# A change to a kernel

A Trainium2 kernel in raw Bass. Each change is traced through the code before it is run; then its result is given, and at the end why.

## The inputs

From the reference program:

~~~python
D_MODEL = 1024
BATCH = 1
SEQ = 512
DEPTH = 2
GRID_W = 64
CTX_LEN = 256
EPS = 1e-6
F_GROUPS = 4
F_GROUP_DIM = D_MODEL // 16
F_WIDTH = F_GROUPS * F_GROUP_DIM
M_HEADS = 4
M_HEAD_DIM = 3 * D_MODEL // 32
M_WIDTH = M_HEADS * M_HEAD_DIM
M_CHUNK = 64
K_CONV = 5
A_HEADS = 4
A_NOPE = 64
A_ROPE = 32
A_V = 3 * D_MODEL // 32
A_WIDTH = A_HEADS * A_V
Q_LORA = D_MODEL // 4
KV_LORA = D_MODEL // 8
Q_BLOCK = 128
ROPE_THETA = 10000.0
MLP_HIDDEN = 4 * D_MODEL
IN_WIDTHS = (F_WIDTH, M_WIDTH, M_WIDTH, M_WIDTH, M_WIDTH, 4 * M_HEADS, Q_LORA, KV_LORA, A_ROPE)
IN_WIDTH = F_WIDTH + 4 * M_WIDTH + 4 * M_HEADS + Q_LORA + KV_LORA + A_ROPE
MIX_WIDTH = F_WIDTH + M_WIDTH + A_WIDTH
HEAD_DIM = 64
A_Q_HEADS = 8
A_KV_HEADS = 2
B_GROUPS = ((128, 1), (512, 4), (2048, 16))
B_HEADS = 4
N_B = len(B_GROUPS)
D_FF = 4 * D_MODEL
A_Q_W = A_Q_HEADS * HEAD_DIM
A_KV_W = A_KV_HEADS * HEAD_DIM
B_W = B_HEADS * HEAD_DIM
IN_W = sum(IN_SIZES)
_drawn_inputs = setup_inputs
def setup_inputs(seed=0):
    out = dict(first_inputs(seed))
    for name, value in second_inputs(seed + 1).items():
        if name != "x":
            out[name + "_2"] = value
    return out
def setup_inputs(seed=0):
    import zlib
    import numpy as np
    out = dict(_drawn_inputs(seed))
    spreads = {}
    factors = {'g_norm1': 8.0,
     'g_norm2': 4.667,
     'g_mlstm': 8.0,
     'g_q_norm': 8.0,
     'g_kv_norm': 8.0,
     'g_final': 3.007,
     'g_mix_2': 4.308,
     'q_norm_a_2': 8.0,
     'k_norm_a_2': 8.0,
     'q_norm_b_2': 8.0,
     'k_norm_b_2': 8.0}
    for name, (base, spread) in spreads.items():
        noise = np.random.default_rng([zlib.crc32(name.encode()), seed]).standard_normal(out[name].shape)
        drawn = base * np.exp(spread * noise) if base else spread * noise
        out[name] = __import__('jax').numpy.asarray(drawn.astype(out[name].dtype))
    for name, factor in factors.items():
        out[name] = (out[name] * factor).astype(out[name].dtype)
    return out
~~~

## The kernel

This version passes the check below. Parts that the changes do not touch are left out, as marked.

~~~python
from contextlib import ExitStack, contextmanager
import concourse.bass as bass
from concourse import mybir
P = 128
D = 1024
KC = D // P
S = 512
C = 256
T_ALL = S + C
NT = S // P
NTC = T_ALL // P
EPS = 1e-6
MH, MD = 4, 96
NOPE, ROPE, AV = 64, 32, 96
# ... lines 15 to 24 left out
MODT = 24
MASK_COLS = 2 * 448 + 2 * P
MOD_FIRST, MOD_RING = 6, 3
MOD_EARLY, MOD_NORM, MOD_FOLD = 14, 4, 6
# ... lines 29 to 45 left out
    def next(self, key, k=1):
        self.count[key] = self.count.get(key, 0) + k
        return self._value(key)
# ... lines 49 to 70 left out
def program(nc, io, per_pass):
    with ExitStack() as ctx:
        def sb(name, shape, dt=F32):
            return ctx.enter_context(nc.sbuf_tensor(name, shape, dt))
        def sem(name):
            return ctx.enter_context(nc.semaphore(name))
        x = sb("x", [P, KC, T_ALL])
        h_hi = sb("h_hi", [P, KC, T_ALL], F32R)
        h_lo = sb("h_lo", [P, KC, T_ALL], F32R)
        u_hi = sb("u_hi", [P, 4, T_ALL], F32R)
        u_lo = sb("u_lo", [P, 4, T_ALL], F32R)
# ... lines 82 to 85 left out
        ident = sb("ident", [P, P])
# ... lines 87 to 95 left out
        pp = [ctx.enter_context(nc.psum_tensor(f"pair{i}", [P, PAIR_COLS], F32)) for i in range(4)]
        H32, U32 = h_hi[:].bitcast(F32), u_hi[:].bitcast(F32)
        def six(v):
            return v.rearrange("p a b -> p (a b)").rearrange("p (a b) -> p a b", b=S)
        u6_hi, u6_lo, U632 = six(u_hi[:]), six(u_lo[:]), six(U32)
# ... lines 101 to 115 left out
        job_act = sem("job_for_act")
        job_dve = sem("job_for_dve")
        pair_free = [sem(f"pair_free{i}") for i in range(4)]
# ... lines 119 to 121 left out
        own_dve = sem("own_dve")
# ... lines 123 to 141 left out
        sq_free = sem("square_free")
        rope_done = sem("rope_done")
        pv_done = sem("pv_done")
        num_free = sem("num_free")
        mla_ready = sem("mla_head_split")
        mla_scores = sem("mla_scores_for_max")
        mla_shift = sem("mla_shift_ready")
# ... lines 149 to 154 stand in the diff
        x_done = sem("x_chunk_final")
        h_ready = sem("h_chunk_ready")
        gates_in = sem("gates_in_sbuf")
        last_sq = sem("last_square")
        mod_folded = sem("mod_folded")
        fold_done = sem("first_fold_done")
        fold_used = sem("first_fold_used")
# ... lines 162 to 192 left out
        f_v = area(1536, NTC, 512)
# ... lines 194 to 198 left out
        ac = area(768, NTC, 36)
        emc = area(984, NTC, 36)
        va = area(1200, NTC, MH, MD + 1)
        G0 = 1200 + NTC * MH * (MD + 1)
# ... lines 203 to 215 left out
        hh0 = area(HH0, NTC, MD)
        hh1 = area(HH0 + 576, NTC, MD)
        hsq = area(HH0 + 1152, NTC, MD)
# ... lines 219 to 229 left out
        a_va = area(A0, NTC, MH, P)
        a_p = [area(A0 + NTC * MH * P + i * T_ALL, T_ALL) for i in range(3)]
        a_t1 = area(A0 + NTC * MH * P + 3 * T_ALL, S)
        a_t2 = area(A0 + NTC * MH * P + 3 * T_ALL + S, S)
        a_sum = area(A0 + NTC * MH * P + 3 * T_ALL + 2 * S, T_ALL, parts=96)
        a_q = [a_sq[:, i, :] for i in range(2)]
        a_kn = [a_r[0:64, :], a_acc[0:64, :]]
        a_y = a_acc[0:96, :]
# ... lines 238 to 244 stand in the diff
        b_cos = area(2 * P, S)
        b_sin = area(2 * P + S, S)
        B0 = 2 * P + 2 * S
        g_qh, g_ql = u6_hi[:, 0:4, :], u6_lo[:, 0:4, :]
        g_kh, g_kl = u6_hi[:, 4, :], u6_lo[:, 4, :]
        g_nm, g_sel = u6_hi[:, 5, :], u6_lo[:, 5, 0:P]
# ... lines 251 to 286 left out
        def gqa_halves(j):
            out = []
            for kv in range(2):
                r, m = slice(64 * kv, 64 * kv + 64), slice(64 * kv, 64 * kv + 8)
                out.append(([(g_qh[r, j, :], g_kh[r, :]), (g_ql[r, j, :], g_kh[r, :]), (g_qh[r, j, :], g_kl[r, :])],
                            (g_nm[m, :], g_sel[m, 64 * kv + 2 * j + kv:64 * kv + 2 * j + kv + 1]
                             .to_broadcast([8, P]))))
# ... lines 294 to 309 left out
        def dil_mask(n):
            at, k = ((0, 448), (448, 448), (896, P), (896 + P, P))[n]
            m = d_mask[:, at:at + k].unsqueeze(1)
            return m.to_broadcast([P, 2, k]) if n < 2 else m.unsqueeze(1).to_broadcast([P, 2, NT, P])
# ... lines 314 to 329 left out
        def decay_parts(j, d, ctx_q):
            cols, diag = spans(j, d, ctx_q)
            out = []
            for lo, hi in cols:
# ... lines 334 to 376 left out
        def _(pe):
# ... lines 378 to 399 left out
            def feature_job(w, kc, rows, c0, m, width, rhs, n, p, signal, k_wait=None):
                take_pair(p)
                for k in range(kc):
                    if k_wait:
                        k_wait(k)
                    for i, (a, b) in enumerate(passes(w, rhs)):
# ... lines 406 to 410 left out
            def first_jobs(w, outs, n, signals):
                for k in range(KC):
                    h_wait(k)
                    for c, out in enumerate(outs):
                        for i, (a, b) in enumerate(passes(w, H)):
# ... lines 416 to 426 left out
            U, H = (u_hi, u_lo), (h_hi, h_lo)
            def token_job(w, c0, m, width, toks, p, signal):
                take_pair(p)
                for at, tok in toks:
                    for k in range(KC):
                        for i, (a, b) in enumerate(passes(H, w)):
                            mm = pe.matmul(pp[p][:, at:at + m], a[:, k, tok], b[:, k * width + c0:k * width + c0 + m],
# ... lines 434 to 441 left out
            def first_mod():
                pe.wait_ge(dve_pe, t.next(dve_pe))
                rows = (pp[0], pp[1], pp[0], pp[2])
                def folded(f):
                    pe.wait_ge(fold_done, f + 1)
                    for c in range(2):
                        for v in range(2):
                            at = S + (MODT - MOD_FOLD + f) * 4 + c * 2 + v
                            mm = pe.matmul(pp[3][:, at:at + 1], fold_first[f % 2][:, v, c * P:(c + 1) * P], ones[:, 0:1],
# ... lines 451 to 468 left out
            def turn(g, rows, blocks):
                pe.wait_ge(rows_in, t.next(rows_in))
                for c in range(blocks):
                    at = S + 16 * g + 2 * c
                    mm = pe.transpose(pp[3][:, at:at + 2], rows[:, c * P:(c + 1) * P], ident[0:2, 0:2])
                mm.then_inc(rows_turned, 1)
            def norm(n):
# ... lines 476 to 481 left out
                mm.then_inc(job_act, 1)
# ... lines 483 to 501 left out
            def first_down(w, n):
                def part(c, ks):
                    for k in ks:
                        if c == 0:
                            pe.wait_ge(hid_lo, t.next(hid_lo) + 2)
                        for i, (a, b) in enumerate(passes(w, U)):
# ... lines 508 to 516 left out
            def mlp_group(n, layer, i, first_group):
                for half in range(2):
                    w = tile()
                    if first_group and half == 0:
                        take_pair(0)
                        take_pair(1)
                        first_jobs(w, (pp[0], pp[1]), n, (job_act, tile_used))
                        continue
                    for c in range(2):
                        feature_job(w, KC, P, c * P, P, 256, H, n, (2 * half + c) % 3, tile_used if c else job_act)
# ... lines 527 to 542 left out
            def fourier(n):
# ... lines 544 to 546 left out
                first_jobs(w, (pp[0], pp[1]), n, (job_act, tile_used))
# ... lines 548 to 560 left out
                for c in range(2):
                    cols = [slice(c * 256 + a * P, c * 256 + (a + 1) * P) for a in range(2)]
                    parts = [(pp[c][:, 0:S], f_v[:, i, cols[a]], f_c[:, a, i, :], i + a == 0, i == NT - 1 and a == 1)
                             for i in range(NT) for a in range(2)]
                    if n > S:
                        parts += [(pp[c][:, S:n], f_v[:, NT + i, cols[a]], f_cc[:, a, i, :], i + a == 0, i + a == 2)
                                  for i in range(2) for a in range(2)]
                    plain_job(c, parts, job_act)
                out_proj(2, P, n, 1, 8, 1024)
            def mlstm(n):
# ... lines 571 to 574 left out
                for v in range(2):
                    w = tile()
                    for i in range(3):
                        toks = [(a * 192, slice((2 * i + a) * P, (2 * i + a + 1) * P)) for a in range(2)]
                        token_job(w, 0, 192, 192, toks, 1 - (3 * v + i) % 2, tile_used if i == 2 else job_act)
                pe.wait_ge(dve_pe, t.next(dve_pe))
                for p, src in ((0, gi), (1, ga)):
                    take_pair(p)
                    for i in range(NTC):
                        mm = pe.transpose(pp[p][:, i * 36:(i + 1) * 36], src[:, i * P:(i + 1) * P], ident[0:36, 0:36])
                    mm.then_inc(job_dve if p == 0 else job_act, 1)
                barrier()
                def project():
                    w = tile()
                    feature_job(w, KC, P, 0, MD, 192, H, n, 0, job_act)
                    feature_job(w, KC, P, MD, MD, 192, H, T_ALL, 1, tile_used)
                def turn_output(p):
# ... lines 592 to 594 left out
                    for i in range(n // P):
                        mm = pe.transpose(pp[p][0:MD, i * P:(i + 1) * P], hh0[:, i, :], ident[:])
                    mm.then_inc(job_dve, 1)
                project()
                for h in range(MH):
# ... lines 600 to 616 left out
                    for j in range(NTC):
                        if j + 1 < NTC:
# ... lines 619 to 621 left out
                        for d in range(2):
                            pe.wait_ge(weighted, t.next(weighted))
                            for lo, hi in spans(j, d, ctx_q)[0]:
                                for at in range(lo, hi, P):
                                    i = at // P
                                    col = i * 97 if i < NT else S + (i - NT) * 97
                                    first = j == i == 0 or j == i == NT
                                    mm = pe.matmul(pp[2 + d][:, col:col + 97], wgt[d][j % 2][:, at:at + P],
                                                   va[:, j, h, :], start=first, stop=j == NTC - 1,
# ... lines 631 to 634 left out
                feature_job(w, KC, P, 0, P, 256, H, n, 0, job_act)
# ... lines 636 to 639 left out
            def mla(n):
                w = tile()
                feature_job(w, KC, P, 0, P, 256, H, T_ALL, 3, job_act)
# ... lines 643 to 654 left out
                plain_job(1, [(pp[1][:, a:b], ones[:], a_acc[:, a:b], True, True) for a, b in segments(n)], job_act)
                pair_read(3)
                plain_job(2, [(pp[2][:, a:b], ones[:], a_ks[:, a:b], True, True) for a, b in segments(T_ALL)], job_act)
                out()
                out()
                def queries(h, p):
                    plain_job(p, [(pp[p][:, a:b], a_hw[:, (2 * h + k) * P:(2 * h + k + 1) * P], a_cq[:, k, a:b],
                                   k == 0, k == 1) for k in range(2) for a, b in segments(n)], job_act)
                def keys(i, p):
                    at = 2 * MH * P + i * P
                    plain_job(p, [(pp[p][:, a:b], a_hw[:, at:at + P], a_ckv[:, a:b], True, True)
                                  for a, b in segments(T_ALL)], job_act)
                def values(i, p):
                    at = 2 * MH * P + MH * NOPE
                    plain_job(p, [(pp[p][:, a * S:a * S + MH * AV], a_ckv[:, (2 * i + a) * P:(2 * i + a + 1) * P],
                                   a_hw[:, at:at + MH * AV], True, True) for a in range(2)], job_act)
                def three(a, b):
                    return ((a[0], b[0]), (a[1], b[0]), (a[0], b[1]))
                def maxima(h, part):
                    if part == 0:
                        pe.wait_ge(mla_ready, t.next(mla_ready))
                    for i in range(2 * part, min(2 * part + 2, n // P)):
                        p = 2 + i % 2
                        take_pair(p)
                        for m, (q, k) in enumerate(three((q_hi[h], q_lo[h]), (k_hi[h], k_lo[h]))):
                            for a, b in ([(0, S), (S, T_ALL)] if i < NT else [(S, T_ALL)]):
                                mm = pe.matmul(pp[p][:, a:b], q[:, i * P:(i + 1) * P], k[:, a:b],
                                               start=(m == 0), stop=(m == 2))
                        mm.then_inc(mla_scores, 1)
                def by_key(s):
# ... lines 685 to 698 stand in the diff
                    p = 2 + h % 2
                    pair_read(s % 2)
                    if c == 0:
                        take_pair(p)
                    for a, b in segments(S if c < NT else n):
                        mm = pe.matmul(pp[p][:, a:b], a_va[:, c, h, :], a_p[s % 3][:, a:b],
                                       start=(c == (NT if a else 0)), stop=(c == NTC - 1))
# ... lines 706 to 731 left out
                values(2, 1)
                maxima(3, 0)
                out()
                maxima(3, 1)
                maxima(3, 2)
                pair_read(2)
                pair_read(3)
# ... lines 739 to 745 stand in the diff
                    if s:
                        outputs(s - 1)
                w = tile()
                def part(c, heads):
                    for h in heads:
                        for i, (a, b) in enumerate(passes(w, U)):
                            for lo, hi in segments(n):
# ... lines 753 to 768 left out
            def bank_product(w, c0, width, slot, signal, k_wait=None):
                take_pair(slot)
                for k in range(KC):
                    if k_wait:
                        k_wait(k)
                    for i, (a, b) in enumerate(passes(w, H)):
# ... lines 775 to 777 left out
            def bank_rope(slot, sq, qg):
                pair_read(slot)
                take_pair(2)
                pe.matmul(bank(2), b_blk, sq, start=True, stop=True).then_inc(job_act, 1)
                take_pair(3)
                pe.matmul(bank(3), b_perm, qg, start=True, stop=True).then_inc(job_dve, 1)
            def gqa():
                for p in range(4):
                    pair_read(p)
                def by_feature(w, ks):
                    if 0 in ks:
                        take_pair(1)
                    for k in ks:
                        for n, (a, b) in enumerate(passes(w, H)):
# ... lines 792 to 794 left out
                def turned():
                    take_pair(1)
                    for c in range(NT):
                        mm = pe.transpose(bank(1)[:, c * P:(c + 1) * P], g_vt[:, c * P:(c + 1) * P], ident[:])
                    mm.then_inc(job_act, 1)
# ... lines 800 to 836 left out
                first_jobs(tile(), (bank(0), bank(1)), S, (job_act, tile_used))
# ... lines 838 to 840 left out
                bank_product(w, 0, 256, 0, job_act)
# ... lines 842 to 848 left out
                bank_product(w, 0, 256, 0, job_act)
# ... lines 850 to 863 left out
                for i in range(NT):
                    mm = pe.transpose(bank(2)[0:8, i * P:(i + 1) * P], g_mx[:, i, :], ident[:])
# ... lines 866 to 871 left out
                bank_product(w, 0, 256, 0, job_act)
                outputs(4 * NT - 1)
                bank_product(w, P, 256, 1, tile_used)
            def dilated():
# ... lines 876 to 882 left out
                def scores(n, b, by_key):
                    g = max(n - 1, 0)
                    hi = [dil_part(u6_hi, h_hi, g, a) for a in range(2)]
# ... lines 886 to 889 left out
                    for at, width, c, w in dil_blocks(n):
                        for fixed, window in ((hi[0], hi[1]), (lo[0], hi[1]), (hi[0], lo[1])):
                            for hh in range(2):
                                rows = slice(64 * hh, 64 * hh + 64)
                                mm = pe.matmul(dil_unit(b)[:, hh, at:at + width], dil_block(fixed, n, c)[rows],
# ... lines 895 to 903 left out
                def turn(b):
                    pe.wait_ge(dl_max, t.next(dl_max))
                    take_unit(b)
                    for a in range(2):
                        for c in range(NT):
                            mm = pe.transpose(dil_unit(b)[0:2, a, c * P:(c + 1) * P], d_mx[a][:, c, :], ident[:])
# ... lines 910 to 913 left out
                def shifted(n, b):
                    if n == 0:
                        pe.wait_ge(dl_shift, t.next(dl_shift))
                    parts = [(at, width, d_nat[:, w]) for at, width, _, w in dil_blocks(n)] if n < 2 else [(0, S, d_res)]
                    for at, width, shift in parts:
                        for hh in range(2):
                            rows = slice(64 * hh, 64 * hh + 2)
                            mm = pe.matmul(dil_unit(b)[:, hh, at:at + width],
                                           ident[rows, 65 * hh:65 * hh + 1].to_broadcast([2, P]),
# ... lines 923 to 927 left out
                def outputs(pr, n):
# ... lines 929 to 931 left out
                    for i, (at, width, c, w) in enumerate(dil_blocks(n)):
                        for hh in range(2):
# ... lines 934 to 936 left out
                            mm = pe.matmul(out, v, d_p[(4 * pr + n) % 3][:, hh, at:at + width],
                                           start=(n == i == 0), stop=(n == 3), skip_group_check=True)
                    mm.then_inc(dl_used, 1)
                def values(w, i):
                    take_pair(i)
                    for a in range(2):
                        tok = slice((2 * i + a) * P, (2 * i + a + 1) * P)
                        for k in range(KC):
                            for n, (x_, w_) in enumerate(passes(H, w)):
# ... lines 946 to 948 left out
                    mm.then_inc(tile_used if i else job_act, 1)
                def turned(c):
                    take_pair(c)
                    for r in range(NT):
                        mm = pe.transpose(bank(c)[:, r * P:(r + 1) * P], d_vt[c][:, r * P:(r + 1) * P], ident[:])
                    mm.then_inc(job_act, 1)
                for pr in range(2):
                    if pr:
                        w = tile()
                        bank_product(w, 0, 256, 0, job_act)
                        outputs(0, 3)
                    for i in range(6):
                        if pr + i and i + 1 < 6:
                            if i % 2:
                                w = tile()
                            bank_product(w, (i + 1) % 2 * P, 256, (i + 1) % 2, job_act if i % 2 else tile_used)
                        bank_rope(i % 2, r_sq[i % 2], r_qg[i % 2])
                    if pr == 0:
# ... lines 967 to 975 left out
                        bank_product(w, 0, 256, 0, job_act)
# ... lines 977 to 983 left out
                        bank_product(w, 0, 256, 0, job_act)
# ... lines 985 to 992 left out
                    else:
# ... lines 994 to 996 left out
                        bank_product(w, 0, 256, 0, job_act)
# ... lines 998 to 1003 left out
                        bank_product(w, 0, 256, 0, job_act)
# ... lines 1005 to 1014 left out
            def gates():
                for i in range(2, 8):
                    w = tile()
                    for c in range(2):
                        bank_product(w, c * P, 256, (2 * i + c + 2) % 4, tile_used if c else job_act)
# ... lines 1020 to 1062 left out
        def _(act):
# ... lines 1064 to 1071 left out
            def finish(ins, *signals):
                ins.then_inc(own_act, 1)
                act.wait_ge(own_act, t.next(own_act))
                for s in signals:
                    act.sem_inc(s, 1)
# ... lines 1077 to 1082 left out
            def job(last=False):
                if last:
                    act.wait_ge(tile_used, t.now("split", 1))
                else:
                    act.wait_ge(job_act, t.next(job_act))
            def rsqrt_mean(out, psum, width, p, to=act_dve):
                finish(act.activation(out, psum, ACT.Ln, bias=eps[0:out.shape[0], 0:1], scale=1.0 / width),
                       *([pair_free[p]] if p is not None else []))
                act.activation(out, out, ACT.Exp, scale=-0.5).then_inc(to, 1)
# ... lines 1092 to 1097 left out
            def first_mod():
# ... lines 1099 to 1102 left out
                act.activation(cact[:], cvec, ACT.Exp, scale=-1.0).then_inc(act_dve, 1)
# ... lines 1104 to 1135 left out
            def norm(n, which=None, fresh=False, early=None):
# ... lines 1137 to 1146 left out
                finish(act.activation(n_r[:, 0:n], pp[0][:, 0:n], ACT.Ln, bias=eps[:, 0:1], scale=1.0 / D), pair_free[0])
                act.activation(n_r[:, 0:n], n_r[:, 0:n], ACT.Exp, scale=-0.5).then_inc(act_dve, 1)
                for j in range(KC):
                    act.wait_ge(dve_act, t.next(dve_act))
                    for s, (a, b) in enumerate(segments(n)):
                        ins = act.activation(h_hi[:, j, a:b], n_t[j % 4][:, a:b], ACT.Identity,
                                             bias=mod[:, 24 * which + j, s:s + 1])
                    ins.then_inc(act_dve, 1)
            def mlp(n, layer):
# ... lines 1156 to 1158 left out
                def group(i, last):
# ... lines 1160 to 1162 left out
                    for half in range(2):
                        split()
                        for c in range(2):
# ... lines 1166 to 1169 left out
                            act.activation(u_hi[:, 2 * half + c, 0:n], m_r[c][:, 0:n], ACT.Square).then_inc(hid_hi, 1)
# ... lines 1171 to 1189 left out
            def fourier(n):
# ... lines 1191 to 1194 left out
                for c in range(2):
                    job()
                    act.activation(u_hi[:, c, 0:n], pp[c][:, 0:n], ACT.Copy).then_inc(act_dve, 1)
                split()
            def mlstm(n):
# ... lines 1200 to 1209 left out
                finish(act.activation(ga, ga, ACT.Exp, scale=-1.0))
# ... lines 1211 to 1220 left out
                act.activation(emc.rearrange("p a b -> p (a b)"), pp[1][:, 0:NTC * 36], ACT.Exp).then_inc(pair_free[1], 1)
# ... lines 1222 to 1238 left out
                def output(h):
                    act.wait_ge(dve_act, t.next(dve_act))
                    act.activation(u_hi[0:MD, h, 0:n], yf[:, 0:n], ACT.Copy).then_inc(act_dve, 1)
                def spread(h):
                    for d in range(2):
                        row = 32 * d + h
                        act.dma_start(negm_b[d], io["rows"][row:row + 1, :].to_broadcast([P, T_ALL])).then_inc(negm_in, 16)
# ... lines 1246 to 1251 left out
                for h in range(MH):
# ... lines 1253 to 1270 left out
                    for j in range(NTC):
# ... lines 1272 to 1276 left out
                        for d in range(2):
# ... lines 1278 to 1281 left out
                            if j == NTC - 1 and d:
# ... lines 1283 to 1296 left out
            def mla(n, layer):
# ... lines 1298 to 1307 left out
                act.activation(a_ks, a_ckv, ACT.Square).then_inc(pair_free[3], 1)
                split()
                job()
                rsqrt_mean(a_r[:, 0:n], pp[1][:, 0:n], 256, 1)
                job()
                rsqrt_mean(a_ks, pp[2][:, 0:T_ALL], 128, 2)
                act.wait_ge(dve_act, t.next(dve_act))
# ... lines 1315 to 1320 stand in the diff
                def keys(i):
                    job()
                    act.activation(k_hi[2 * i][0:64], pp[1][0:64, 0:T_ALL], ACT.Copy)
                    finish(act.activation(a_kn[i], pp[1][64:128, 0:T_ALL], ACT.Copy), act_dve)
                    act.activation(k_hi[2 * i + 1][0:64], a_kn[i], ACT.Copy).then_inc(act_dve, 1)
                def high_q(h):
                    act.wait_ge(dve_act, t.next(dve_act))
                    act.activation(q_hi[h][:, 0:n], a_q[h % 2][0:96, 0:n], ACT.Copy).then_inc(act_dve, 1)
# ... lines 1329 to 1334 left out
                def sums(h):
                    act.wait_ge(mla_used, t.now("mla_base") + NTC * (h + 1) + 3)
# ... lines 1337 to 1339 left out
                def high(h):
                    act.wait_ge(dve_act, t.next(dve_act))
                    act.activation(u_hi[0:96, h, 0:n], a_y[:, 0:n], ACT.Copy).then_inc(act_dve, 1)
# ... lines 1343 to 1346 left out
                queries(1)
                high_q(1)
                queries(2)
                high_q(2)
                keys(1)
                queries(3)
                values(0, 1)
# ... lines 1354 to 1362 stand in the diff
                    act.wait_ge(mla_used, t.next(mla_used))
                    k = S if c < NT else n
                    act.activation(a_p[s % 3][:, 0:k], pp[s % 2][:, 0:k], ACT.Exp, scale=96 ** -0.5)\
                       .then_inc(pair_free[s % 2], 1)
                    if c == 0 and h:
                        sums(h - 1)
                    if c == 4 and h:
# ... lines 1370 to 1372 left out
                t.next("mla_base", MH * NTC)
# ... lines 1374 to 1377 left out
            def rope_scaled(slot, col, qg, sq):
                act.wait_ge(rope_done, t.next(rope_done))
                act.activation(qg, bank(slot), ACT.Copy, scale=prm[:, col:col + 1]).then_inc(act_pool, 1)
# ... lines 1381 to 1384 left out
            def gqa():
                act.dma_start(arena[:, 0:B0], io["brope"][0]).then_inc(const_in["gqa"], 16)
                act.activation(g_sel, ident[:], ACT.Copy)
# ... lines 1388 to 1414 left out
                act.activation(g_nm[0:8, :], bank(2)[0:8, :], ACT.Copy, scale=-1.0)
                act.activation(g_nm[64:72, :], bank(2)[0:8, :], ACT.Copy, scale=-1.0).then_inc(maxt_sb, 1)
# ... lines 1417 to 1424 left out
                for s in range(4 * NT):
                    act.wait_ge(st_ready, t.next(st_ready))
                    act.wait_ge(st_used, t.next(st_used))
                    act.activation(g_p[s % 3].rearrange("p a b -> p (a b)"), pp[s % 2][:], ACT.Exp, scale=64 ** -0.5)\
# ... lines 1429 to 1437 left out
            def dilated():
# ... lines 1439 to 1464 left out
                def probs(pr, n, b):
# ... lines 1466 to 1468 left out
                    finish(act.activation(d_p[(4 * pr + n) % 3][:, :, 0:k], dil_unit(b)[:, :, 0:k], ACT.Exp,
                                          scale=64 ** -0.5),
# ... lines 1471 to 1525 left out
            def gates():
# ... lines 1527 to 1537 left out
                for i in range(4):
                    split()
                    for c in range(2):
                        act.wait_ge(dve_act, t.next(dve_act))
                        act.activation(h_hi[:, 2 * i + c, 0:S], mx_f[2 * c], ACT.Copy).then_inc(act_dve, 1)
# ... lines 1543 to 1548 left out
            act.dma_start(ident[:], io["ident"]).then_inc(const_in["start"], 16)
# ... lines 1550 to 1573 left out
        def _(dve):
# ... lines 1575 to 1589 left out
            def finish(ins, *signals):
                ins.then_inc(own_dve, 1)
                dve.wait_ge(own_dve, t.next(own_dve))
                for s in signals:
                    dve.sem_inc(s, 1)
# ... lines 1595 to 1601 left out
            def job(last=False):
                if last:
                    dve.wait_ge(tile_used, t.now("split", 1))
                else:
                    dve.wait_ge(job_dve, t.next(job_dve))
            def heard(k=1):
                dve.wait_ge(act_dve, t.next(act_dve, k))
            def residual(j, n, p, which, squares=False):
                for s, (a, b) in enumerate(segments(n)):
                    ins = dve.scalar_tensor_tensor(x[:, j, a:b], pp[p][:, a:b], mod[:, 16 + 24 * which + j, s:s + 1],
                                                   x[:, j, a:b], ALU.mult, ALU.add)
# ... lines 1613 to 1676 left out
            def set_half(which, col):
                at = 24 * which
# ... lines 1679 to 1688 left out
            def norm(n, which=None, fresh=False):
# ... lines 1690 to 1694 left out
                if which is None:
                    for j in range(KC):
                        finish(dve.scalar_tensor_tensor(x[:, j, 0:n], x[:, j, 0:n], gfin[:, j:j + 1], n_r[:, 0:n],
                                                        ALU.mult, ALU.mult), x_done)
                    return
                def scaled(j):
                    if j >= 4:
                        dve.wait_ge(h_ready, t.now(h_ready) - (KC - j + 3))
                    for s, (a, b) in enumerate(segments(n)):
                        ins = dve.scalar_tensor_tensor(n_t[j % 4][:, a:b], x[:, j, a:b], gain[:, which, j, s:s + 1],
                                                       n_r[:, a:b], ALU.mult, ALU.mult)
                    ins.then_inc(dve_act, 1)
                def low(j):
                    heard()
                    for s, (a, b) in enumerate(segments(n)):
# ... lines 1710 to 1720 left out
            def mlp(n, layer):
# ... lines 1722 to 1725 left out
                def group(last):
                    for half in range(2):
                        split()
                        for c in range(2):
# ... lines 1730 to 1733 left out
                            dve.tensor_tensor(u_lo[:, 2 * half + c, 0:n], m_f[c][:, 0:n], U32[:, 2 * half + c, 0:n],
# ... lines 1735 to 1748 left out
            def fourier(n):
# ... lines 1750 to 1757 left out
                for c in range(2):
                    heard()
                    dve.tensor_tensor(u_lo[:, c, 0:n], pp[c][:, 0:n], U32[:, c, 0:n], ALU.subtract)\
                       .then_inc(pair_free[c], 1)
                out_proj(n, 1, 8)
            def mlstm(n):
# ... lines 1764 to 1778 left out
                finish(dve.tensor_tensor_scan(gb, gones, gf, 0.0, ALU.mult, ALU.add))
                finish(dve.tensor_tensor(gp, gp, gb, ALU.subtract))
                finish(dve.tensor_tensor_scan(gf, gp, gp, 0.0, ALU.max, ALU.max))
                dve.scalar_tensor_tensor(gb, gb, -1.0, gf, ALU.mult, ALU.subtract)
                finish(dve.tensor_scalar(gf, gf, -1.0, None, ALU.mult))
# ... lines 1784 to 1791 left out
                dve.tensor_copy(ac.rearrange("p a b -> p (a b)"), pp[0][:, 0:NTC * 36]).then_inc(pair_free[0], 1)
                barrier()
                dve.wait_ge(pool_dve, t.next(pool_dve))
                def normalise(h):
                    groups = [(0, NT, 0)] + ([(NT, NTC, S)] if ctx_q else [])
                    for d in range(2):
                        row = 32 * d + h
                        out = (hh0, hh1)[d]
                        def num(lo, hi, at):
                            return pp[2 + d][:, at:at + (hi - lo) * 97].rearrange("p (a b) -> p a b", b=97)
                        for lo, hi, at in groups:
                            ins = dve.tensor_copy(c_den[:, lo:hi], num(lo, hi, at)[:, :, 96])
                        finish(ins)
                        finish(dve.tensor_tensor(c_mx[:, 0:nt], c_den[:, 0:nt], emc[:, 0:nt, row], ALU.max))
                        finish(dve.scalar_tensor_tensor(c_mx[:, 0:nt], c_den[:, 0:nt], -1.0, c_mx[:, 0:nt],
                                                        ALU.mult, ALU.max))
                        finish(dve.reciprocal(c_rd[d][:, 0:nt], c_mx[:, 0:nt]))
                        for lo, hi, at in groups:
                            ins = dve.tensor_tensor(out[:, lo:hi, :], num(lo, hi, at)[:, :, 0:96],
                                                    c_rd[d][:, lo:hi].unsqueeze(2).to_broadcast([P, hi - lo, MD]),
                                                    ALU.mult)
# ... lines 1813 to 1817 left out
                    dve.tensor_tensor(hh0[:, 0:nt, :], hh0[:, 0:nt, :],
                                      c_rr[:, 0:nt].unsqueeze(2).to_broadcast([P, nt, MD]), ALU.mult).then_inc(dve_pe, 1)
                def output(h):
                    p, free = (1, pair_free[1]) if h == MH - 1 else (2, num_free)
                    job()
                    finish(dve.scalar_tensor_tensor(yf[:, 0:n], pp[p][0:MD, 0:n], prm[0:MD, PGM + h:PGM + h + 1],
                                                    og[:, 0:n], ALU.mult, ALU.mult), free, dve_act)
                    heard()
                    finish(dve.tensor_tensor(u_lo[0:MD, h, 0:n], yf[:, 0:n], U32[0:MD, h, 0:n], ALU.subtract),
                           *([dve_pe] if h == MH - 1 else []))
                def convolve(h, a):
                    lo = 0 if a or ctx_q else 258
                    out = co[a][:, lo:770]
                    for k in range(5):
                        w = prm[0:MD, PCONV + (a * MH + h) * 5 + k:PCONV + (a * MH + h) * 5 + k + 1]
                        if k == 0:
                            ins = dve.tensor_scalar(out, pad[a][:, lo:770], w, None, ALU.mult)
                        else:
                            ins = dve.scalar_tensor_tensor(out, pad[a][:, lo + k:770 + k], w, out, ALU.mult, ALU.add)
                        finish(ins, *([dve_act] if k == 4 else []))
                def silu(a):
                    heard()
                    lo = 0 if a or ctx_q else 258
                    finish(dve.scalar_tensor_tensor(co[a][:, lo:770], co[a][:, lo:770], MD ** -0.5 if a == 0 else 1.0,
                                                    ce[a][:, lo:770], ALU.mult, ALU.mult),
# ... lines 1843 to 1845 left out
                for h in range(MH):
# ... lines 1847 to 1863 left out
                    for j in range(NTC):
                        job()
                        dve.wait_ge(pv_done, t.next(pv_done))
                        for d in range(2):
                            cols, _ = spans(j, d, ctx_q)
                            heard()
                            for lo, hi in cols:
                                ins = dve.tensor_tensor(wgt[d][j % 2][:, lo:hi], pp[S_PAIR[j]][:, lo:hi],
                                                        dec[d][j % 2][:, lo:hi], ALU.mult)
# ... lines 1873 to 1882 left out
            def mla(n):
# ... lines 1884 to 1891 left out
                dve.tensor_tensor(a_t1[R, :], pp[0][R, 0:S], a_cos[R, :], ALU.mult)
                finish(dve.tensor_tensor(a_t2[R, :], pp[0][X, 0:S], a_sin[X, :], ALU.mult), pair_free[0])
                finish(dve.tensor_tensor(a_kr[R, 0:S], a_t1[R, :], a_t2[R, :], ALU.add), dve_act)
                heard()
                for c in range(2):
                    ins = dve.scalar_tensor_tensor(a_cq[:, c, 0:n], a_cq[:, c, 0:n], prm[:, PGQ + c:PGQ + c + 1],
                                                   a_r[:, 0:n], ALU.mult, ALU.mult)
                ins.then_inc(dve_pe, 1)
                heard()
                finish(dve.scalar_tensor_tensor(a_ckv, a_ckv, prm[:, PGKV:PGKV + 1], a_ks, ALU.mult, ALU.mult), dve_pe)
                def queries(h):
                    heard()
                    q = a_q[h % 2]
                    dve.tensor_tensor(a_t1[R, :], q[R, 0:S], a_cos[R, :], ALU.mult)
                    finish(dve.tensor_tensor(a_t2[R, :], q[X, 0:S], a_sin[X, :], ALU.mult))
                    finish(dve.tensor_tensor(q[R, 0:S], a_t1[R, :], a_t2[R, :], ALU.add), dve_act)
                def low_q(h):
                    heard()
                    finish(dve.tensor_tensor(q_lo[h][:, 0:n], a_q[h % 2][0:96, 0:n], q_32[h][:, 0:n], ALU.subtract),
                           dve_act, *([mla_ready] if h else []))
                def keys(i):
                    heard()
                    finish(dve.tensor_tensor(k_lo[2 * i][0:64], pp[1][0:64, 0:T_ALL], k_32[2 * i][0:64], ALU.subtract),
                           pair_free[1])
                    heard()
                    finish(dve.tensor_tensor(k_lo[2 * i + 1][0:64], a_kn[i], k_32[2 * i + 1][0:64], ALU.subtract))
# ... lines 1918 to 1951 left out
                queries(3)
                maxima(2, 0)
                low_q(3)
                out(6)
                maxima(2, 1)
                maxima(2, 2)
                maxima(3, 0)
# ... lines 1959 to 1964 stand in the diff
                    finish(dve.tensor_tensor(a_y[:, 0:n], pp[2 + h % 2][0:96, 0:n], a_sum[:, 0:n], ALU.mult),
                           pair_free[2 + h % 2], dve_act)
                    heard()
                    finish(dve.tensor_tensor(u_lo[0:96, h, 0:n], a_y[:, 0:n], U32[0:96, h, 0:n], ALU.subtract), mla_y)
                j = 0
                for _ in range(2):
                    split()
# ... lines 1972 to 1975 left out
            def bank_rope(tm, qc, root, hi, lo, source, back):
                job()
                finish(dve.tensor_tensor(tm, bank(3), b_sin, ALU.mult), pair_free[3])
# ... lines 1979 to 1981 left out
                finish(dve.tensor_tensor(tm, tm, root, ALU.mult))
                finish(dve.tensor_copy(hi, source))
                finish(dve.tensor_tensor(lo, source, back, ALU.subtract), rope_done)
            def gqa():
# ... lines 1986 to 2008 left out
                for j in range(4):
# ... lines 2010 to 2014 left out
                    dve.tensor_tensor(y[0:64, :], bank(4 + 2 * (j % 2))[0:64, :], g_sum[0:64, :], ALU.mult)
                    finish(dve.tensor_tensor(y[64:128, :], bank(5 + 2 * (j % 2))[64:128, :], g_sum[64:128, :], ALU.mult),
# ... lines 2017 to 2019 left out
            def dilated():
                def rope(i):
                    g, a = i // 2, i % 2
                    hi, back, lo = (dil_part(t6, th, g, a) for t6, th in ((u6_hi, h_hi), (U632, H32), (u6_lo, h_lo)))
# ... lines 2024 to 2033 left out
                def maxima(n, b):
                    finish(masked(n, b))
                    if n < 2:
                        for at, width, c, _ in dil_blocks(n):
                            ins = dve.tensor_reduce(d_mx[0][:, c, :], dil_unit(b)[:, :, at:at + width], AX.X, ALU.max)
# ... lines 2039 to 2041 left out
                def merged():
                    finish(dve.tensor_tensor(d_mx[1], d_mx[1], d_mx[2], ALU.max))
                    finish(dve.tensor_scalar(mxg[:, 0:16], mxg[:, 0:16], -1.0, None, ALU.mult), dl_max)
# ... lines 2045 to 2054 left out
                def scaled(pr):
                    heard()
                    finish(dve.reciprocal(d_sum, d_sum))
                    dve.tensor_tensor(d_y[pr][0:64], halves(bank(6)[0:64, :]), d_sum[0:64], ALU.mult)
                    finish(dve.tensor_tensor(d_y[pr][64:128], halves(bank(7)[64:128, :]), d_sum[64:128], ALU.mult),
# ... lines 2060 to 2104 left out
            def gates():
# ... lines 2106 to 2109 left out
                for i in range(4):
                    split()
                    for c in range(2):
# ... lines 2113 to 2115 left out
                        dve.tensor_tensor(a, pp[c][:, 0:S], gate[0][:, j, :], ALU.mult)
                        finish(dve.tensor_tensor(b, pp[c][:, S:2 * S], gate[1][:, j, :], ALU.mult), pair_free[c])
# ... lines 2118 to 2147 left out
        def _(pool):
# ... lines 2149 to 2157 left out
            def mlp(n, layer):
                def group():
                    for i in range(4):
                        pool.wait_ge(hid_hi, t.next(hid_hi))
                        pool.wait_ge(hid_lo, t.next(hid_lo))
                        pool.tensor_tensor(m_f[i % 2][:, 0:n], m_r[i % 2][:, 0:n], m_r[i % 2][:, 0:n], ALU.mult)\
# ... lines 2164 to 2168 left out
            def mlstm(n):
# ... lines 2170 to 2178 left out
                for h in range(MH):
                    pool.wait_ge(negm_in, t.next(negm_in, 32))
                    pool.wait_ge(dve_pool, t.next(dve_pool))
                    for j in range(NTC):
# ... lines 2183 to 2192 left out
            def mla():
# ... lines 2194 to 2197 left out
                for h in range(MH):
                    pool.wait_ge(own_pool, t.next(own_pool))
                    ins = pool.tensor_tensor(k_lo[h][R], a_kr[R, :], k_32[h][R], ALU.subtract)
                    ins.then_inc(own_pool if h < MH - 1 else pool_dve, 1)
            def rope_cos(part, qg, qc):
                for i in part:
                    pool.wait_ge(act_pool, t.next(act_pool))
                    pool.wait_ge(rope_done, t.next(rope_done))
                    pool.tensor_tensor(qc[i % 2], qg[i % 2], b_cos, ALU.mult).then_inc(pool_dve, 1)
# ... lines 2207 to 2231 left out
def _w_tile(w, cols=None, rows=P):
# ... lines 2233 to 2361 left out
def _pack(a):
# ... lines 2363 to 2366 left out
    def cols(v):
# ... lines 2368 to 2408 left out
    out.update(prm=prm, cv=np.ascontiguousarray(cv.transpose(1, 0, 2, 3).reshape(P, -1)), modw=modw, headw=headw)
# ... lines 2410 to 2428 left out
~~~

## The check

Each version is built for the chip and then run in the instruction-level simulator with its race detector on. The run must end, and the outputs must be finite and agree with the reference within bounds. A version can fail by a data race, a semaphore race, a deadlock, NaN or inf, wrong values, a read of memory that it has not written, or a refusal by the build. The simulator fills memory that was never written with NaN and refuses most reads of bytes that still belong to an earlier tile.

## Change 1, to the kernel above

~~~diff
--- before.py
+++ after.py
@@ -149,6 +149,7 @@
         mla_by_key = sem("mla_scores_by_key")
         mla_used = sem("mla_probs_used")
         mla_y = sem("mla_output_split")
+        mla_turned = sem("mla_maxima_turned")
         head_w = sem("head_weights_in")
         out_done = sem("out_done")
         x_in = sem("x_in")
@@ -238,7 +239,8 @@
         a_kr, a_ks = a_p[0], a_p[1]
         q_hi, q_lo, q_32 = ([v[0:96, h, :] for h in range(MH)] for v in (h_hi, h_lo, H32))
         k_hi, k_lo, k_32 = ([v[0:96, MH + h, :] for h in range(MH)] for v in (h_hi, h_lo, H32))
-        a_shift, a_sel = u_lo[0:MH, 3, :], u_hi[0:MH, 3, 0:P]
+        a_shift, a_sel = ([v[96:96 + MH, at + h, :] for h in range(MH)] for v, at in ((h_hi, 0), (h_hi, MH)))
+        q_ext, k_ext = ([h_hi[0:96 + MH, at + h, :] for h in range(MH)] for at in (0, MH))
         a_mx = mxg[:, 0:NTC * MH].rearrange("p (a b) -> p a b", b=MH)
         b_perm = area(0, P)
         b_blk = area(P, P)
@@ -685,14 +687,12 @@
                     h, c = s // NTC, s % NTC
                     take_pair(s % 2)
                     cols = segments(S if c < NT else n)
-                    for m, (k, q) in enumerate(three((k_hi[h], k_lo[h]), (q_hi[h], q_lo[h]))):
+                    for m, (k, q) in enumerate(((k_hi[h], q_lo[h]), (k_lo[h], q_hi[h]), (k_ext[h], q_ext[h]))):
+                        if m == 2 and s % (2 * NTC) == 0:
+                            pe.wait_ge(mla_shift, t.next(mla_shift))
                         for a, b in cols:
-                            pe.matmul(pp[s % 2][:, a:b], k[:, c * P:(c + 1) * P], q[:, a:b], start=(m == 0), stop=False)
-                    if s == 0:
-                        pe.wait_ge(mla_shift, t.next(mla_shift))
-                    for a, b in cols:
-                        mm = pe.matmul(pp[s % 2][:, a:b], a_sel[:, h:h + 1].to_broadcast([MH, P]), a_shift[:, a:b],
-                                       start=False, stop=True)
+                            mm = pe.matmul(pp[s % 2][:, a:b], k[:, c * P:(c + 1) * P], q[:, a:b], start=(m == 0),
+                                           stop=(m == 2))
                     mm.then_inc(mla_by_key, 1)
                 def outputs(s):
                     h, c = s // NTC, s % NTC
@@ -739,7 +739,7 @@
                 take_pair(2)
                 for i in range(n // P):
                     mm = pe.transpose(pp[2][0:MH, i * P:(i + 1) * P], a_mx[:, i, :], ident[:])
-                mm.then_inc(job_act, 1)
+                mm.then_inc(mla_turned, 1)
                 for s in range(MH * NTC + 1):
                     if s < MH * NTC:
                         by_key(s)
@@ -1315,6 +1315,8 @@
                 for h in range(MH):
                     ins = act.activation(k_hi[h][64:96], a_kr[64:96, :], ACT.Copy)
                 ins.then_inc(act_pool, 1)
+                for h in range(MH):
+                    act.activation(a_sel[h], ident[0:MH, h:h + 1].to_broadcast([MH, T_ALL]), ACT.Copy)
                 def queries(h):
                     job()
                     finish(act.activation(a_q[h % 2][:, 0:n], pp[1][:, 0:n], ACT.Copy), pair_free[1], act_dve)
@@ -1354,9 +1356,10 @@
                 high_q(3)
                 values(1, 0)
                 values(2, 1)
-                job()
-                act.activation(a_sel, ident[0:MH, :], ACT.Copy)
-                finish(act.activation(a_shift[:, 0:n], pp[2][0:MH, 0:n], ACT.Copy, scale=-1.0), pair_free[2], mla_shift)
+                act.wait_ge(mla_turned, t.next(mla_turned))
+                for h in range(2):
+                    ins = act.activation(a_shift[h][:, 0:n], pp[2][0:MH, 0:n], ACT.Copy, scale=-1.0)
+                finish(ins, mla_shift)
                 for s in range(MH * NTC):
                     h, c = s // NTC, s % NTC
                     act.wait_ge(mla_by_key, t.next(mla_by_key))
@@ -1959,6 +1962,11 @@
                 out(7)
                 maxima(3, 1)
                 maxima(3, 2)
+                dve.wait_ge(mla_shift, t.next(mla_shift))
+                for h in range(2, MH):
+                    ins = dve.tensor_scalar(a_shift[h][:, 0:n], pp[2][0:MH, 0:n], -1.0, None, ALU.mult)
+                t.next(mla_shift)
+                finish(ins, pair_free[2], mla_shift)
                 for h in range(MH):
                     heard()
                     finish(dve.reciprocal(a_sum[:, 0:n], a_sum[:, 0:n]))
~~~

### Trace

1. The hunks, in order.
 - Semaphore `mla_turned` is added.
 - `a_shift` and `a_sel` leave `u_lo`/`u_hi` chunk 3. They become lists of `h_hi[96:100, h, :]` (chunks 0..3) and `h_hi[96:100, 4+h, :]` (chunks 4..7). `q_ext` and `k_ext` are rows 0:100 of the same chunks.
 - `by_key`: the three products are reordered, the last uses 100 rows, the separate shift matmul goes, and `mla_shift` is awaited at s = 0 and s = 12.
 - The PE transposes into pair 2 signal `mla_turned` instead of `job_act`.
 - ACT writes `a_sel` early, over T_ALL = 768 columns.
 - ACT waits `mla_turned`, writes shift copies 0 and 1, and increments `mla_shift`. It no longer frees pair 2.
 - DVE waits `mla_shift`, writes copies 2 and 3, frees pair 2 and increments `mla_shift`.

2. Do the views overlay the right heads? `zip`-like unpacking over `((h_hi, 0), (h_hi, MH))` gives `a_shift[h]` in chunk h and `a_sel[h]` in chunk 4+h. `q_hi[h]` is `h_hi[0:96, h]` and `k_hi[h]` is `h_hi[0:96, MH + h]`. So `q_ext[2]` is chunk 2: rows 0:96 are q_hi[2] and rows 96:100 the shifts. `k_ext[2]` is chunk 6 with `a_sel[2]`, and mixing of heads does not occur.

3. Arithmetic. The old products were hi·hi, k_lo·q_hi and k_hi·q_lo. The new list is `(k_hi, q_lo), (k_lo, q_hi), (k_ext, q_ext)`. Row 96+r of `k_ext[h]` is `ident[r, h]`, one only at r = h. Row 96+r of `q_ext[h]` is minus the maximum of head r. The contraction therefore adds minus the maximum of head h, as the removed matmul did. The shift is still held in an F32R tensor, and any rounding is common to all keys of a query, so the softmax cancels it.

4. Accumulation flags. For c < 4, `segments(S)` gives one range. For other cases the second range starts at S = 512 columns, which in fp32 is the next 2 KiB bank. Each bank gets start on m = 0 and stop on m = 2. The Trainium skill states that a first matmul clears written-bits over its whole bank on the quadrants it writes. Here each open group has its own bank, and all outputs cover 128 partitions. Rows 96 against 100 concern the contraction only.

5. Operand legality. ACT reads `pp[2][0:4]` or `ident[0:4]` and writes at partition 96. DVE reads PSUM once, with an immediate -1.0, and writes SBUF. The kernel already moves between start partitions, as in `act.activation(g_nm[64:72, :], bank(2)[0:8, :]...)`. The start 96 with four partitions stays inside one quadrant. The PE operands are both F32R, start at partition 0, and have at most 512 moving columns and 128 stationary columns. The hang form of two SBUF inputs in different quadrants does not arise: `tensor_scalar` here has one tensor input.

6. Is `a_sel` written while H is still being read? The write follows ACT's `job()` for pair 2, which waits on the PE product over `a_ks`. The projection from H into pair 3 precedes that product, and the ones for `a_cq` feed the sum over `a_acc` before it. The Trainium skill says matmuls complete in program order, so earlier PE reads have ended. Later PE work printed includes `out()`, and `queries`, `keys`, `values`, which read `a_cq`, `a_ckv`, `a_hw`, and `maxima`, which reads rows 0:96 of the chunks; the body of `out` is left out. `a_sel` also sits in the very chunks whose rows 64:96 ACT has just overwritten.

7. Are rows 96:100 disjoint from concurrent access? Pool's `k_lo[h][R]` subtraction reads `k_32[h]`, a view of rows 0:96 only. `maxima` reads `q_hi` and `k_hi`, rows 0:96. At s = 0 the products m = 0, 1 may run while ACT writes copies 0 and 1; they read rows 0:96. At s = 12 product m = 1 reads `q_hi[2]` rows 0:96 while DVE may write rows 96:100. All are different partitions.

8. Who orders the new rows before the read? At s = 0, m = 2, PE waits `mla_shift` at 1. ACT's `finish(ins, mla_shift)` waits for its last copy; copy 0 and the four `a_sel` writes are earlier on ACT's FIFO. Head 1 (s = 6..11) needs copy 1, covered by the same count. At s = 12, `12 % (2 * 6) == 0`, so PE waits for 2, which only DVE's increment after copies 2 and 3 supplies. Head 3 (s = 18..23) needs copy 3, also covered. Columns 0:n are written and `segments(n)` reads no more; `a_sel` covers all 768 key columns.

9. Semaphore counts. Per call `mla_shift` rises by ACT then DVE: two. PE's counter takes two `next` calls (s = 0 and 12 in 0..23). DVE's takes one in the wait and one in the bare `t.next(mla_shift)`. ACT never waits on it. Could PE's wait for 1 be met by the wrong increment? DVE increments only after `dve.wait_ge(mla_shift, ...)` has seen ACT's, so the first is always ACT's. `job_act` loses one increment and one `job()` together. `mla_turned` has one increment and one wait. How the counter carries across passes is in lines left out.

10. Pair 2. PE's `outputs(0)`, after `by_key(1)`, calls `take_pair(2)`. The release formerly came from ACT; now DVE sends it once. DVE started after ACT's `finish`, so both readers have ended, and ACT and DVE do not read the bank together. The count for pair 2 is unchanged.

11. Could the new DVE wait close a cycle? DVE has finished `maxima(3, 2)`, which the PE transposes need. PE's transposes precede `by_key`. ACT reaches `mla_turned` after `values(2, 1)`, whose PE job comes before `maxima(3, 0)`. ACT then needs only `mla_turned`. DVE follows, and PE at `outputs(0)` gets pair 2. ACT's exponentials for s = 0 need `mla_by_key`, given before `outputs(0)`. DVE's next `heard()` depends on `sums(0)`, which ACT issues at s = 6. No cycle appears.

12. Removed old tenants: `u_hi`/`u_lo` chunk 3 held the shift. Now `high(3)` and the matching subtraction write rows 0:96 there with no competing reader. Uninitialised rows are not introduced, since output rows are 0:96 as before.

13. Weighing. No fault is found. The riskiest access is PE's read of `q_ext[2]` and `q_ext[3]`, written by another engine; `if m == 2 and s % (2 * NTC) == 0:` with the wait for the second increment closes it. What remains is left-out bookkeeping and the detector's partition granularity. The forecast is a pass.

Verdict before the run: it passes the check (chance of passing: 85 in 100).

### Result

The version passed the check. It also gave the right result on a Trainium2 chip.

## Why change 1 passed

A near version failed with a data race:

~~~text
PsumBankConflict: PSUM bank conflict (core 0): Activation READ(pair2) and the earlier DVE READ(pair2) both use PSUM bank 4, partitions 0-31, and nothing orders them: the earlier instruction is DVE instruction #458 and engine Activation is only synchronized with DVE instructions through #456.
Prior Instruction I-17508 : DVE TensorScalarPtr out=[dt.float32r@h_hi_set+592128:[[6144, 4], [1, 768]]] in=[dt.float32@pair2_set:[[1024, 4], [1, 768]], -1] op0=AluOpType.mult reverse0=False op1=AluOpType.bypass reverse1=False apply_transpose=False is_tensor_scalar_addr=False is_scalar_tensor_tensor=False is_tensor_tensor_scan=False negate_second_output=False  update:S[own_dve]++1
[cut]
~~~

From that version to this one:

~~~diff
--- before.py
+++ after.py
@@ -1963,8 +1963,7 @@
                 maxima(3, 1)
                 maxima(3, 2)
-                dve.wait_ge(mla_turned, t.next(mla_turned))
+                dve.wait_ge(mla_shift, t.next(mla_shift))
                 for h in range(2, MH):
                     ins = dve.tensor_scalar(a_shift[h][:, 0:n], pp[2][0:MH, 0:n], -1.0, None, ALU.mult)
-                dve.wait_ge(mla_shift, t.next(mla_shift))
                 t.next(mla_shift)
                 finish(ins, pair_free[2], mla_shift)
~~~

The easiest break is pair 2, which now has two reading engines. ACT reads `pp[2][0:MH, 0:n]` for copies 0 and 1, and DVE reads the same rows for copies 2 and 3. The Trainium skill's PSUM page says two different engines on one bank and quadrant collide even when both only read; the message states the same rule, so page and message agree.

What keeps this version right is `dve.wait_ge(mla_shift, t.next(mla_shift))` ahead of the DVE loop. ACT's `finish(ins, mla_shift)` raises that semaphore only after its last copy has completed, so DVE's first read follows ACT's last.

In the near version DVE waited on `mla_turned` before the loop and on `mla_shift` only after it. ACT also waits on `mla_turned`, so both engines were released by the same transposes. The message names the pair: "Activation READ(pair2) and the earlier DVE READ(pair2)" on bank 4, partitions 0-31. The prior instruction is a DVE multiply by -1 from `pair2_set` into `h_hi_set`, four rows of 768 columns, which is the new `tensor_scalar`. The late wait ordered only DVE's signals after ACT, not its reads.

The trace in hindsight. The forecast was right. Step 10 decided it: "DVE started after ACT's `finish`", so the two engines "do not read the bank together"; step 9 adds that DVE's increment comes only after ACT's. One clause of step 7 is false: at s = 12 DVE can no longer be writing rows 96:100, because PE's `take_pair(2)` in `outputs(0)`, reached at s = 1, needs the release that `finish(ins, pair_free[2], mla_shift)` sends only after DVE's copies; the step's conclusion stands. Recounted: two `mla_shift` increments, PE waits at s = 0 and 12 of 24, `sums(0)` at s = 6. Step 13 ranked PE's read of `q_ext[2]` as riskiest, while the near run broke at the pair 2 read that step 10 had closed. Step 6 left the body of `out` open and step 9 the carrying of counters across passes, both on left-out lines; step 13 left the detector's partition granularity. The passing check raises none of these as a fault, and the chip run gave the right result.

To carry over. When a copy out of one PSUM bank and quadrant is split between ACT and DVE, check that the second engine's wait stands before its first read and proves the first engine's last read complete; a shared wait on the PE producer does not order two readers.
